# A change to a kernel

A Trainium2 kernel in raw Bass. Each change is traced through the code before it is run; then its result is given, and at the end why.

## The inputs

From the reference program:

~~~python
D_MODEL = 1024
BATCH = 1
SEQ = 512
DEPTH = 2
N_MIXERS = 2
N_RET_LAYERS = (DEPTH + 1) // 2
N_GDN_LAYERS = DEPTH // 2
RET_HEADS = 4
RET_QK_DIM = D_MODEL // RET_HEADS
RET_V_DIM = 2 * D_MODEL // RET_HEADS
RET_QK_W = RET_HEADS * RET_QK_DIM
RET_V_W = RET_HEADS * RET_V_DIM
RET_IN_W = 2 * RET_QK_W + 2 * RET_V_W
RET_CHUNK = 128
ROPE_BASE = 10000.0
GDN_HEADS = 8
GDN_K_DIM = D_MODEL // GDN_HEADS
GDN_V_DIM = D_MODEL // GDN_HEADS
GDN_QK_W = GDN_HEADS * GDN_K_DIM
GDN_V_W = GDN_HEADS * GDN_V_DIM
GDN_CONV_CH = 2 * GDN_QK_W + GDN_V_W
GDN_IN_W = GDN_CONV_CH + GDN_V_W + 2 * GDN_HEADS
GDN_CHUNK = 64
CONV_WIDTH = 4
D_FF = 4 * D_MODEL
EPS = 1e-6
kernel_name = "hybrid_retention_gated_deltanet_trunk"
_drawn_inputs = setup_inputs
def setup_inputs(seed: int = 0) -> dict:
    key = jax.random.key(seed)
    ks = jax.random.split(key, 16)
    nr, nd = N_RET_LAYERS, N_GDN_LAYERS
    nrm = jax.random.normal
    x = nrm(ks[0], (BATCH, SEQ, D_MODEL), jnp.float32)
    norm_gains = 1.0 + 0.02 * nrm(ks[1], (DEPTH, 4, D_MODEL), jnp.float32)
    ret_w_in = nrm(ks[2], (nr, D_MODEL, RET_IN_W), jnp.float32) * D_MODEL ** -0.5
    ret_gn_gain = 1.0 + 0.02 * nrm(ks[3], (nr, RET_V_W), jnp.float32)
    ret_w_out = nrm(ks[4], (nr, RET_V_W, D_MODEL), jnp.float32) * RET_V_W ** -0.5
    gdn_w_in = nrm(ks[5], (nd, D_MODEL, GDN_IN_W), jnp.float32) * D_MODEL ** -0.5
    gdn_conv_w = nrm(ks[6], (nd, CONV_WIDTH, GDN_CONV_CH), jnp.float32) * CONV_WIDTH ** -0.5
    gdn_a_log = jnp.log(jax.random.uniform(ks[7], (nd, GDN_HEADS), jnp.float32, 1.0, 16.0))
    dt = jnp.exp(jax.random.uniform(ks[8], (nd, GDN_HEADS), jnp.float32,
                                    float(np.log(1e-3)), float(np.log(1e-1))))
    gdn_dt_bias = dt + jnp.log(-jnp.expm1(-dt))
    gdn_norm_gain = 1.0 + 0.02 * nrm(ks[9], (nd, GDN_V_DIM), jnp.float32)
    gdn_w_out = nrm(ks[10], (nd, GDN_V_W, D_MODEL), jnp.float32) * GDN_V_W ** -0.5
    mlp_w_up = nrm(ks[11], (DEPTH, D_MODEL, D_FF), jnp.float32) * D_MODEL ** -0.5
    mlp_w_down = nrm(ks[12], (DEPTH, D_FF, D_MODEL), jnp.float32) * D_FF ** -0.5
    return {"x": x, "norm_gains": norm_gains,
            "ret_w_in": ret_w_in, "ret_gn_gain": ret_gn_gain, "ret_w_out": ret_w_out,
            "gdn_w_in": gdn_w_in, "gdn_conv_w": gdn_conv_w, "gdn_a_log": gdn_a_log,
            "gdn_dt_bias": gdn_dt_bias, "gdn_norm_gain": gdn_norm_gain, "gdn_w_out": gdn_w_out,
            "mlp_w_up": mlp_w_up, "mlp_w_down": mlp_w_down}
def setup_inputs(seed=0):
    import zlib
    import numpy as np
    out = dict(_drawn_inputs(seed))
    spreads = {}
    factors = {}
    for name, (base, spread) in spreads.items():
        noise = np.random.default_rng([zlib.crc32(name.encode()), seed]).standard_normal(out[name].shape)
        drawn = base * np.exp(spread * noise) if base else spread * noise
        out[name] = __import__('jax').numpy.asarray(drawn.astype(out[name].dtype))
    for name, factor in factors.items():
        out[name] = (out[name] * factor).astype(out[name].dtype)
    return out
~~~

## The kernel

This version passes the check below. Parts that the changes do not touch are left out, as marked.

~~~python
from contextlib import ExitStack
import numpy as np
import concourse.bass as bass
from concourse import mybir
F32 = mybir.dt.float32
F32R = mybir.dt.float32r
U8 = mybir.dt.uint8
BF16 = mybir.dt.bfloat16
ALU = mybir.AluOpType
ACT = mybir.ActivationFunctionType
AX = mybir.AxisListType
P = 128
D = 1024
T = 512
KT = D // P
TT = T // P
# ... lines 17 to 23 left out
UNITS = GH * TT
BLOCK = 32
CK = 4
GC = 512
HALF_TILES = FF // 2 // P
def shape_constants():
    half = RQK // 2
    inv_freq = (np.float32(10000.0) ** (-np.arange(half, dtype=np.float32) / np.float32(half))).astype(np.float32)
    angle = (np.arange(T, dtype=np.float32)[None, :] * inv_freq[:, None]).astype(np.float32)
    rope = np.stack([np.cos(angle), np.sin(angle)], axis=1).astype(np.float32)
    gap = np.arange(T)[None, :] - np.arange(P)[:, None]
    log_gamma = np.log1p(-(2.0 ** (-5.0 - np.arange(RH, dtype=np.float64))))
    decay = np.where(gap[:, None, :] >= 0, np.exp(log_gamma[None, :, None] * np.maximum(gap, 0)[:, None, :]), 0.0)
    decay = (decay * RQK ** -0.5).astype(np.float32)
    row, col = np.arange(P)[:, None], np.arange(P)[None, :]
    square = np.stack([
        (row == col), (row <= col), np.ones((P, P)),
    ], axis=1).astype(np.float32)
    return {"rope": rope, "decay": decay, "square": square}
class Plan:
    def __init__(self, nc):
        self.nc = nc
        self.at = (nc.sbuf_base + 63) // 64 * 64
    def place(self, size):
        at, self.at = self.at, self.at + (size + 31) // 32 * 32
        assert self.at <= self.nc.sbuf_usable_end, (self.at, self.nc.sbuf_usable_end)
        return at
    def tile(self, name, shape, dtype, at=None):
        size = int(np.prod(shape[1:])) * {U8: 1, BF16: 2}.get(dtype, 4)
        if at is None:
            at = self.place(size)
        return self.nc.alloc_sbuf_tensor_at(name, list(shape), dtype, offset=at)
def hybrid_trunk(nc, x, norm_gains, ret_w_in, ret_gn_gain, ret_w_out, gdn_w_in, gdn_conv_w, gdn_a_log,
                 gdn_dt_bias, gdn_norm_gain, gdn_w_out, mlp_w_up, mlp_w_down, rope_c, decay_c, square_c,
                 out):
    plan = Plan(nc)
    KB = 1024
    square = plan.tile("square", [P, 3, P], F32)
    ident, tri, ones = (square[:, n, :] for n in range(3))
    dump_at = plan.place(2 * KB)
    dump = plan.tile("dump", [P, D], BF16, dump_at)
    stat = plan.tile("stat", [P, 12, TT], F32)
    plan.at = (plan.at + 511) // 512 * 512
    resid = plan.tile("resid", [P, TT, D], F32)
    act_at = plan.place(32 * KB)
    act_hi = plan.tile("act_hi", [P, KT, T], F32R, act_at)
    act_lo = plan.tile("act_lo", [P, KT, T], F32R, act_at + 16 * KB)
    w_raw = plan.tile("w_raw", [P, 2, CK, GC], F32)
    w_hi = plan.tile("w_hi", [P, 2, CK, GC], F32R)
    w_lo = plan.tile("w_lo", [P, 2, CK, GC], F32R)
    gains_at = plan.place(8 * KB)
    gains = plan.tile("gains", [P, 2, D], F32, gains_at)
    SS_MIX, ROOT_MIX, SS_RES, ROOT_RES, NEWTON, RSTD_MIX, RSTD_RES, EPS_COL, SS_HALF, HALF_EPS = \
        0, 1, 2, 3, 4, 7, 8, 9, 10, 11
    eps = stat[:, EPS_COL, 0:1]
    big_at = plan.place(0)
    def big(name, shape, dtype, kb):
        made = plan.tile(name, shape, dtype, big_at + int(kb * KB))
        size = int(np.prod(shape[1:])) * {U8: 1, BF16: 2}.get(dtype, 4)
        assert big_at + int(kb * KB) + size <= nc.sbuf_usable_end
        return made
    normed = big("normed", [P, 2, D], F32, 64)
    mix = big("mix", [P, TT, D], F32, 80)
    warm = big("warm", [P, P + T], BF16, 0)
    raw_side = [big(f"raw_side{n}", [P, CK, GC], F32, 80 + 8 * n) for n in range(2)]
    RAW = [w_raw[:, 0, :, :], w_raw[:, 1, :, :]] + [t[:, :, :] for t in raw_side]
    qk_t = big("qk_t", [P, 2 * KT, T], F32, 0)
    v_tm = big("v_tm", [P, TT, 2 * D], F32, 32)
    gate = big("gate", [P, TT, 2 * D], F32, 64)
    rope_tmp = big("rope_tmp", [P, 4, T], F32, 64)
    rope = big("rope", [P, 2, T], F32, 72)
    score = plan.tile("score", [P, 2, TT, T], F32, act_at)
    decay = plan.tile("decay", [P, RH, T], F32, act_at + 16 * KB)
    bn = plan.tile("bn", [P, RH * TT, 16], F32, act_at + 24 * KB)
    centred = plan.tile("centred", [P, 3, RV], F32, act_at + 26 * KB)
    BN_MEAN, BN_VAR, BN_ROOT, BN_NEWTON, BN_RSTD = 6, 7, 8, 9, 12
    y_hi = big("y_hi", [P, VT, T], F32R, 0)
    y_lo = big("y_lo", [P, VT, T], F32R, 32)
    hid_hi = big("hid_hi", [P, HALF_TILES, T], F32R, 0)
    hid_lo = big("hid_lo", [P, HALF_TILES, T], F32R, 32)
# ... lines 104 to 113 stand in the diff
    gq = big("gq", [P, GH, T], F32, 32)
    gz = big("gz", [P, 2, TT, GC], F32, 48)
    neg_l_t = big("neg_l_t", [P, UNITS, P], F32, 64)
    k_tok = [plan.tile("k_tok0", [P, UNITS // 2, P], F32, gains_at), big("k_tok1", [P, UNITS // 2, P], F32, 64)]
    x_in = big("x_in", [P, GH, P], F32, 72)
    o_in = big("o_in", [P, GH, P], F32, 76)
    block_l = big("block_l", [P, BLOCK, BLOCK], F32, 56)
    block_tmp = big("block_tmp", [P, BLOCK, BLOCK], F32, 60)
    attn = big("attn", [P, UNITS, P], F32, 80)
    go_hi = big("go_hi", [P, KT, T], F32R, 0)
    go_lo = big("go_lo", [P, KT, T], F32R, 32)
    ba_hi = big("ba_hi", [P, KT, P], F32R, 32)
    ba_lo = big("ba_lo", [P, KT, P], F32R, 36)
    ba_t = big("ba_t", [P, T], F32, 56)
    ba_cols = big("ba_cols", [P, TT, 2 * GH], F32, 58)
    conv_rows = big("conv_rows", [CONV * 3 * KT, P], F32, 59)
    ba_raw = big("ba_raw", [P, KT, 2 * GH], F32, 96.25)
    col = big("col", [P, 13, UNITS], F32, 96.25)
    (BETA, G, NEG_GCUM, EXP_G, EXP_TOT, EXP_REST, SS_K, SS_Q, R_K, N_K, R_Q, S_U, S_V) = range(13)
    EXP_G_Q = SS_Q
    z_gain = big("z_gain", [P, P], F32, 97.875)
    conv_w = big("conv_w", [P, CONV, 3 * KT], F32, 98.875)
    head_rows = big("head_rows", [P, 4, GH], F32, 99.25)
    g_rows = big("g_rows", [UNITS, P], F32, 62)
    g_spread = nc.dram_tensor("g_spread", (UNITS, P), F32, kind="Internal").ap()
    ct = plan.tile("ct", [P, 16, UNITS], F32, dump_at)
    inv_t = plan.tile("inv_t", [P, UNITS, P], F32, act_at)
    upright = plan.tile("upright", [P, UNITS, BLOCK], F32, act_at + 16 * KB)
    half_prod = plan.tile("half_prod", [P, UNITS, BLOCK], F32, act_at + 20 * KB)
    pair = [plan.tile(f"pair{n}", [P, UNITS // 2, 2 * BLOCK], F32, act_at + (24 + 4 * n) * KB) for n in range(2)]
    states = [plan.tile(f"state{n}", [P, GH, P], F32, act_at + (16 + 12 * n) * KB) for n in range(2)]
    o_sq = plan.tile("o_sq", [P, GH, P], F32, act_at + 20 * KB)
    v_new = plan.tile("v_new", [P, GH, P], F32, act_at + 24 * KB)
    block_x = plan.tile("block_x", [P, BLOCK, BLOCK], F32, gains_at)
    squares = plan.tile("squares", [P, 2, TT, P], BF16, gains_at + 4 * KB)
    flipped = plan.tile("flipped", [P, UNITS, BLOCK], F32, gains_at + 4 * KB)
    on = plan.tile("on", [P, TT, 6, GH], F32, dump_at)
    tall = lambda b: b[:, :].rearrange("p (k t) -> p k t", k=4)
    count = [0, 0, 0]
    def take(groups, chunks):
        was = tuple(count)
        for n, more in enumerate((groups, groups * chunks, groups * (chunks - 1))):
            count[n] += more
        return was
    def take_mlp():
        return [(take(4, 2), take(2, 4)) for _ in range(2)]
    RET_QK, RET_V, RET_G, RET_OUT = take(4, 2), take(4, 2), take(4, 2), take(2, 4)
    MLP = [take_mlp()]
    GDN_K, GDN_V, GDN_Q, GDN_Z, GDN_OUT = (take(2, 2) for _ in range(5))
    MLP.append(take_mlp())
    CHUNKS = count[1]
    FIRST_CHUNK = [0, MLP[0][0][0][1], GDN_K[1], MLP[1][0][0][1]]
    NEXT_GROUP = [0, MLP[0][0][0][0], GDN_K[0], MLP[1][0][0][0], count[0]]
    GAIN_ROWS = [(None, (0, 0)), ((0, 1), (0, 2)), ((0, 3), (1, 0)), ((1, 1), (1, 2)), ((1, 3), None)]
    GAINS_LANDED = [16, 48, 80, 112, 128]
    with ExitStack() as ctx:
        bank = [ctx.enter_context(nc.psum_tensor(f"bank{n}", [P, T], F32)) for n in range(8)]
        sems = {}
        def sem(name):
            if name not in sems:
                sems[name] = ctx.enter_context(nc.semaphore(name))
            return sems[name]
        NEAR, FAR = slice(0, P // 2), slice(P // 2, P)
        QUARTERS = [slice(n * BLOCK, (n + 1) * BLOCK) for n in range(P // BLOCK)]
        Q_BANK = (2, 3, 4, 5, 6, 7, 4, 5)
        def batch_units(batch):
            return slice(batch * UNITS // 2, (batch + 1) * UNITS // 2)
        def small_cells(i):
            return slice(i * BLOCK, (i + 1) * BLOCK)
        def pair_cells(i):
            return slice(i * 2 * BLOCK, (i + 1) * 2 * BLOCK)
        def y_bank(n):
            return bank[n if n < 4 else 4 + n % 4]
        def turned(m, k):
            if m < 2:
                return bank[2 * m + k // 4][:, k % 4 * P:(k % 4 + 1) * P]
            return bank[k // 2][:, (2 + k % 2) * P:(3 + k % 2) * P]
        def turned_pieces(m):
            if m < 2:
                return [(4 * h, 4, tall(bank[2 * m + h])) for h in range(2)]
            return [(2 * q, 2, tall(bank[q])[:, 2:4, :]) for q in range(4)]
        class Chain:
            def __init__(self, eng, name):
                self.eng, self.sem, self.n = eng, sem(name), 0
            def link(self, ins):
                self.n += 1
                ins.then_inc(self.sem, 1)
                self.eng.wait_ge(self.sem, self.n)
        w_landed = [sem("w_landed0"), sem("w_landed1")]
        w_high = sem("w_high")
        w_ready = sem("w_ready")
        chunk_used = sem("chunk_used")
        bank_full = sem("bank_full")
        emptied = sem("emptied")
        block = ctx.enter_context(nc.Block())
        @block.sync
        def _(sp):
            def stream(start, groups, w, chunks, col0=0):
                c0 = start[1]
                rows = w.rearrange("(k p) n -> p k n", p=P)
                def load(g, j, cols):
                    if c0 or not isinstance(g, int):
                        sp.wait_ge(w_ready, g * (2 * chunks) + 2 * (c0 + j - 1))
                    sp.dma_start(w_raw[:, j % 2, :, :], rows[:, j * CK:(j + 1) * CK, cols])\
                        .then_inc(w_landed[j % 2], 16)
                if c0 == 0:
# ... lines 220 to 222 left out
                    load(0, 0, slice(col0, col0 + GC))
                    load(0, 1, slice(col0, col0 + GC))
                    for m in (2, 3):
                        sp.dma_start(resid[:, m, :], x[0, m * P:(m + 1) * P, :]).then_inc(sem(f"x_landed{m}"), 16)
                    for j in range(2):
                        sp.dma_start(raw_side[j][:, :, :], rows[:, j * CK:(j + 1) * CK, GC:2 * GC])\
                            .then_inc(sem(f"side_landed{j}"), 16)
                    sp.wait_ge(sem("dve_low"), 1)
                with sp.Fori(0 if c0 else 2, groups) as g:
                    cols = bass.ds(sp.snap(g * GC + col0), GC)
# ... lines 233 to 247 left out
            for m in range(TT):
                sp.wait_ge(sem("residual_low"), m + 1)
                sp.dma_start(out[0, m * P:(m + 1) * P, 0:GC], resid[:, m, 0:GC]).then_inc(sem("stored"), 16)
                sp.wait_ge(sem("residual_done"), 3 * TT + m + 1)
                sp.dma_start(out[0, m * P:(m + 1) * P, GC:D], resid[:, m, GC:D]).then_inc(sem("stored"), 16)
            sp.wait_ge(sem("stored"), 16 * 2 * TT)
        @block.gpsimd
        def _(pool):
            def low_part(raw, before, slot, pieces=1):
                for half in range(2):
                    pool.wait_ge(w_high, before + (half + 1))
                    for n in range(pieces):
                        k = half * CK // 2 + n
                        kt = slice(k, k + CK // 2 // pieces)
                        done = nc.gpsimd.tensor_tensor(LO[slot][:, kt, :], RAW[raw][:, kt, :],
                                                       HI[slot][:, kt, :].bitcast(F32), ALU.subtract)
# ... lines 264 to 270 left out
            def low_head(b):
                c = FIRST_CHUNK[b]
                for j in (0, 1, 2, 3):
                    low_side(c + j, HEAD_SLOTS[b][j])
            def norm_share(b):
                for m in range(2):
# ... lines 277 to 279 left out
                    share = normed[:, m, GC:2 * GC]
                    nc.gpsimd.tensor_tensor(share, resid[:, m, GC:2 * GC], gains[:, 1, GC:2 * GC], ALU.mult)\
# ... lines 282 to 285 left out
            second = slice(CK // 2, CK)
            nc.gpsimd.tensor_tensor(LO[1][:, second, :], RAW[1][:, second, :], HI[1][:, second, :].bitcast(F32),
                                    ALU.subtract).then_inc(w_ready, 2)
            for j in (2, 3):
                low_side(j, HEAD_SLOTS[0][j])
# ... lines 291 to 310 left out
            low_side(GDN_K[1] + 2, HEAD_SLOTS[2][2])
            low_side(GDN_K[1] + 3, HEAD_SLOTS[2][3])
# ... lines 313 to 367 left out
        def _(pe):
# ... lines 369 to 372 left out
            def part(c, j, parity, chunks, m, features_out, a_hi, a_lo, tokens=slice(0, T), fresh=False, slot=None,
                     halfway=None):
                hi, lo = HI[j % 2 if slot is None else slot], LO[j % 2 if slot is None else slot]
                mm = slice(m * P, (m + 1) * P)
                dst = bank[4 * parity + m][:, tokens] if features_out else bank[4 * parity + m][:, :]
                for kt in range(CK):
                    if fresh and kt % (CK // 2) == 0:
                        pe.wait_ge(w_ready, c * 2 + (2 * j + 1 + kt // (CK // 2)))
                    if halfway and kt == CK // 2:
                        halfway()
                    k = j * CK + kt
                    ends = (k == 0, k == chunks * CK - 1)
# ... lines 385 to 389 left out
            def group(c, parity, chunks, features_out, a_hi, a_lo, aside={}, tiles=None, ahead=None):
                for j in range(chunks):
                    if tiles is not None:
                        pe.wait_ge(tiles[0], tiles[1] + CK * (j + 1))
# ... lines 394 to 472 left out
            def warm_up(n):
                for _ in range(n):
                    pe.matmul(bank[7][:, :], warm[:, 0:P], warm[:, P:P + T], start=True, stop=True)
            def first_chunk(tokens):
                hi, lo = HI[0], LO[0]
                for m in range(4):
                    mm = slice(m * P, (m + 1) * P)
                    for kt in range(CK):
                        if m == 0 and kt % (CK // 2) == 0:
                            pe.wait_ge(w_high, kt // (CK // 2) + 1)
                        pe.matmul(bank[m][:, tokens], hi[:, kt, mm], act_hi[:, kt, tokens], start=kt == 0, stop=False)
                        pe.matmul(bank[m][:, tokens], hi[:, kt, mm], act_lo[:, kt, tokens], start=False, stop=False)
                for m in range(4):
                    mm = slice(m * P, (m + 1) * P)
                    for kt in range(CK):
                        if m == 0 and kt % (CK // 2) == 0:
                            pe.wait_ge(w_ready, kt // (CK // 2) + 1)
                        pe.matmul(bank[m][:, tokens], lo[:, kt, mm], act_hi[:, kt, tokens], start=False, stop=False)
            def begin(b, between=None, within=None):
                c = FIRST_CHUNK[b]
                slots = HEAD_SLOTS[b]
                early, late = slice(0, 2 * P), slice(2 * P, T)
# ... lines 495 to 533 left out
            def retention():
                pe.wait_ge(emptied, 4 * (RET_OUT[0] - 1))
                pe.wait_ge(sem("roped"), KT)
                def scores(h):
                    for i in range(TT):
                        if h:
                            pe.wait_ge(sem("decayed"), TT * (h - 1) + i + 1)
                        for d in range(2):
                            done = pe.matmul(bank[i][:, 0:T - i * P], qk_t[:, KT + 2 * h + d, i * P:(i + 1) * P],
                                             qk_t[:, 2 * h + d, i * P:T], start=d == 0, stop=d == 1)
# ... lines 544 to 670 left out
            def delta_projections():
                g0, c0, _ = GDN_K
                def beta_a():
                    pe.wait_ge(sem("ba_low"), 1)
                    for half in range(2):
                        tokens = slice(2 * half * P, 2 * (half + 1) * P)
                        for k in range(KT):
                            done = three(bank[4 + half][:, 2 * P:T], ba_hi[:, k, :], ba_lo[:, k, :],
                                         act_hi[:, k, tokens], act_lo[:, k, tokens], k == 0, k == KT - 1)
                    done.then_inc(sem("ba_full"), 1)
                def small_ones():
                    pe.wait_ge(sem("ba_out"), 2)
                    pe.wait_ge(sem("conv_rows_landed"), 16)
                    for n in range(TT):
                        pe.transpose(bank[6 + n // 2][:, (2 + n % 2) * P:(3 + n % 2) * P], ba_t[:, n * P:(n + 1) * P],
# ... lines 686 to 882 left out
        def _(act):
            chain = Chain(act, "act_step")
            def high(raw, slot=None):
                for half in range(2):
                    kt = slice(half * CK // 2, (half + 1) * CK // 2)
                    act.activation(HI[raw if slot is None else slot][:, kt, :], RAW[raw][:, kt, :], ACT.Copy)\
                        .then_inc(w_high, 1)
            def split_half(c, slot, half):
                act.wait_ge(w_landed[c % 2], 16 * (c // 2))
                kt = slice(half * CK // 2, (half + 1) * CK // 2)
                act.activation(HI[slot][:, kt, :], w_raw[:, c % 2, kt, :], ACT.Copy).then_inc(w_high, 1)
# ... lines 894 to 927 left out
            def half_squares(b):
                for m in range(TT):
                    act.wait_ge(emptied, 4 * (NEXT_GROUP[b] - 2) + m + 1)
                    act.activation(dump[:, 0:GC], mix[:, m, 0:GC], ACT.Square, accum_out=stat[:, SS_HALF, m:m + 1])\
                        .then_inc(sem("half_squared"), 1)
                    act.wait_ge(sem("half_squared"), TT * (b - 1) + m + 1)
            def mix_root(b, m):
                if b == 0:
                    return
                if b % 2:
                    act.wait_ge(bank_full, 4 * (NEXT_GROUP[b] - 1) + m + 1)
                    act.activation(dump[:, 0:GC], bank[4 + m][:, :], ACT.Square, accum_out=stat[:, SS_MIX, m:m + 1])\
                        .then_inc(sem("bank_squared"), 1)
                    act.wait_ge(sem("bank_squared"), TT * (b // 2) + m + 1)
                else:
                    act.wait_ge(emptied, 4 * (NEXT_GROUP[b] - 1) + m + 1)
                    sum_squares(mix[:, m, GC:2 * GC], m, SS_MIX)
# ... lines 945 to 953 left out
            def norm_share(b, m):
                act.wait_ge(sem("share_gained"), 2 * (b - 1) + m + 1)
                act.wait_ge(sem("rstd_made"), TT * b + m + 1)
                share = normed[:, m, GC:2 * GC]
# ... lines 958 to 965 left out
            def head_splits(b, first, last):
                c = FIRST_CHUNK[b]
                for j in range(first, last):
                    split_one(c + j, HEAD_SLOTS[b][j])
# ... lines 970 to 973 left out
            def norms_of_last_mlp(ready):
                c, slots = FIRST_CHUNK[3], HEAD_SLOTS[3]
# ... lines 976 to 996 left out
            def norms(b, ready):
# ... lines 998 to 1013 left out
                else:
                    act.wait_ge(w_landed[0], 16)
                    for m in range(2):
                        high_acts(0, m)
                        kt = slice(m * CK // 2, (m + 1) * CK // 2)
                        act.activation(HI[0][:, kt, :], w_raw[:, 0, kt, :], ACT.Copy).then_inc(w_high, 1)
# ... lines 1020 to 1048 left out
            with act.Fori(0, 2) as i2:
                for p in range(2):
                    i = i2 * 2 + p
                    splits(RET_V, i, 2)
                    for m in range(4):
                        empty(RET_V, i, p, m, v_tm[:, m, bass.ds(i * GC, GC)])
            act.wait_ge(sem("roped"), KT)
            for i in range(4):
# ... lines 1057 to 1059 left out
                for m in range(4):
                    empty(RET_G, i, i % 2, m, gate[:, m, i * GC:(i + 1) * GC], ACT.Silu)
# ... lines 1062 to 1097 left out
            def mlp(layer):
# ... lines 1099 to 1109 left out
                for half, (up, down) in enumerate(MLP[layer]):
# ... lines 1111 to 1119 left out
                    if half == 0:
                        for m in range(TT):
                            empty(down, 0, 0, m, mix[:, m, 0:GC])
                        splits(down, 1, 4)
                        for m in range(TT):
                            empty(down, 1, 1, m, mix[:, m, GC:2 * GC])
# ... lines 1126 to 1146 left out
            for half in range(2):
                act.activation(ba_t[:, 2 * half * P:2 * (half + 1) * P], bank[4 + half][:, 2 * P:T], ACT.Copy)\
# ... lines 1149 to 1351 left out
        def _(dve):
# ... lines 1353 to 1368 left out
            def first_half(b, more):
# ... lines 1370 to 1374 left out
                for m in range(TT):
# ... lines 1376 to 1378 left out
                    dve.tensor_tensor(mix[:, m, 0:GC], mix[:, m, 0:GC], gains[:, 0, 0:GC], ALU.mult)\
                        .then_inc(sem("half_gained"), 1)
            def take_out(b, p, m, more):
                dve.wait_ge(bank_full, 4 * (NEXT_GROUP[b] - 2 + p) + m + 1)
                dst = mix[:, m, p * GC:(p + 1) * GC]
                if p and not more:
                    dve.wait_ge(sem("bank_squared"), TT * (b // 2) + m + 1)
                    dve.tensor_tensor(dst, bank[4 + m][:, :], gains[:, 0, GC:2 * GC], ALU.mult).then_inc(emptied, 1)
# ... lines 1387 to 1394 left out
            def add_mix(b, m):
                dve.wait_ge(sem("half_gained"), TT * b)
                high = slice(GC, 2 * GC)
# ... lines 1398 to 1402 left out
            def norm_tile(b, m):
# ... lines 1404 to 1415 left out
                cols = slice(0, GC if b and m < 2 else D)
                dve.scalar_tensor_tensor(normed[:, m % 2, cols], resid[:, m, cols], col_of(RSTD_RES, m),
                                         gains[:, 1, cols], ALU.mult, ALU.mult).then_inc(sem("normed"), 1)
            def last_tile(m):
                low, high = slice(0, GC), slice(GC, 2 * GC)
# ... lines 1421 to 1438 left out
            def norms(b, more=False):
# ... lines 1440 to 1459 left out
                if b == 0:
                    first = slice(0, CK // 2)
                    dve.wait_ge(w_high, 3)
                    dve.tensor_tensor(LO[1][:, first, :], RAW[1][:, first, :], HI[1][:, first, :].bitcast(F32),
# ... lines 1464 to 1489 left out
            with dve.Fori(0, 4) as i:
                for m in range(TT):
                    dve.wait_ge(emptied, i * 4 + (4 * RET_G[0] + m + 1))
                    g = gate[:, m, bass.ds(i * GC, GC)]
                    dve.tensor_tensor(g, g, gains[:, :, :].rearrange("p a n -> p (a n)")[:, bass.ds(i * GC, GC)],
# ... lines 1495 to 1497 left out
            def decayed(h):
                for i in range(TT):
# ... lines 1500 to 1502 left out
                    dve.tensor_tensor(score[:, h % 2, i, i * P:T], bank[i][:, 0:T - i * P],
                                      decay[:, h, 0:T - i * P], ALU.mult).then_inc(sem("decayed"), 1)
# ... lines 1505 to 1589 left out
            def convolve(gi):
                start, dest, tile0 = order[gi // 2]
                p = gi % 2
                for m in range(4):
                    dve.wait_ge(sem("taps_begun"), 4 * gi + m + 1)
                    for j in range(CONV - 1):
                        back = CONV - 1 - j
                        t = dest[:, 4 * p + m, back:T]
                        w = conv_w[:, j, tile0 + 4 * p + m:tile0 + 4 * p + m + 1]
                        step = dve.scalar_tensor_tensor(t, bank[4 * p + m][:, 0:T - back], w, t, ALU.mult, ALU.add)
# ... lines 1600 to 1792 left out
def kernel(**inputs):
# ... lines 1794 to 1801 left out
    out = nc.dram_tensor("out_dram", (1, T, D), F32, kind="ExternalOutput").ap()
# ... lines 1803 to 1805 left out
~~~

## The check

Each version is built for the chip and then run in the instruction-level simulator with its race detector on. The run must end, and the outputs must be finite and agree with the reference within bounds. A version can fail by a data race, a semaphore race, a deadlock, NaN or inf, wrong values, a read of memory that it has not written, or a refusal by the build. The simulator fills memory that was never written with NaN and refuses most reads of bytes that still belong to an earlier tile.

## Change 1, to the kernel above

~~~diff
--- before.py
+++ after.py
@@ -104,10 +104,13 @@
     relu = big("relu", [P, 4, T], F32, 64)
     side_hi = [big(f"side_hi{n}", [P, CK, GC], F32R, 8 * n) for n in range(4)]
     side_lo = [big(f"side_lo{n}", [P, CK, GC], F32R, 32 + 8 * n) for n in range(4)]
-    HI = [w_hi[:, 0, :, :], w_hi[:, 1, :, :]] + [t[:, :, :] for t in side_hi]
-    LO = [w_lo[:, 0, :, :], w_lo[:, 1, :, :]] + [t[:, :, :] for t in side_lo]
+    HEAD_SHIFT = 192 / KB
+    head_hi = [big(f"head_hi{n}", [P, CK, GC], F32R, 8 * n + HEAD_SHIFT) for n in (1, 2)]
+    head_lo = [big(f"head_lo{n}", [P, CK, GC], F32R, 32 + 8 * n + HEAD_SHIFT) for n in (1, 2)]
+    HI = [w_hi[:, 0, :, :], w_hi[:, 1, :, :]] + [t[:, :, :] for t in side_hi + head_hi]
+    LO = [w_lo[:, 0, :, :], w_lo[:, 1, :, :]] + [t[:, :, :] for t in side_lo + head_lo]
     TAIL_SLOTS = (0, 1, 0, 2)
-    HEAD_SLOTS = [(0, 1, 4, 5), (0, 1, 3, 4), (0, 1, 3, 4), (0, 1, 4, 5)]
+    HEAD_SLOTS = [(0, 1, 4, 5), (0, 1, 6, 7), (0, 1, 6, 7), (0, 1, 4, 5)]
     relu_sq = big("relu_sq", [P, 4, T], F32, 72)
     gk = big("gk", [P, GH, T], F32, 0)
     gv = big("gv", [P, GH, T], F32, 16)
~~~

### Trace

1. The hunks, in order.
 - `HEAD_SHIFT = 192 / KB` adds a shift of 0.1875 KiB.
 - `head_hi` and `head_lo` add four F32R aliases of the `big` area, each [P, CK, GC].
 - `HI` and `LO` grow from six entries to eight, so indices 6 and 7 are the new tiles.
 - `HEAD_SLOTS[1]` and `HEAD_SLOTS[2]` go from (0, 1, 3, 4) to (0, 1, 6, 7). Semaphores, counts and PSUM banks are unchanged.

2. Addresses. One tile is 4 × 512 × 4 = 8192 bytes per partition. `big` uses `int(kb * KB)`, so n = 1 gives 8384 and n = 2 gives 16576, relative to `big_at`.
 - HI[6] is [8384, 16576) and HI[7] is [16576, 24768).
 - LO[6] is [41152, 49344) and LO[7] is [49344, 57536).
 - Old slots 3 and 4 ended at 16384 and 24576 in HI, and at 49152 and 57344 in LO.
 Every offset is a multiple of 32 and well below the tops of existing `big` tiles, so the space assert and element alignment hold.

3. Do the indices reach anything else by slot number? `low_part(raw, before, slot, ...)` indexes `RAW[raw]` and `LO[slot]`; `split_half` writes `HI[slot]` from `w_raw`. RAW has four entries and slot 4 was already in use, so slot is not a RAW index. PE takes `HI[j % 2 if slot is None else slot]`. Writer and reader use the same new name; dtype and shape are those of the side tiles. That part is sound.

4. What lives under the new tiles when head 1 is prepared? `FIRST_CHUNK[1]` is the first MLP chunk, directly after `RET_OUT = take(2, 4)`. Its activations are `y_hi` [P, VT, T] at 0 and `y_lo` at 32 KiB. The `y_hi`/`y_lo` spacing of 32 KiB and four chunks of CK = 4 give 16 tiles, each 512 × 4 = 2048 bytes. Chunk j therefore reads `y_hi` bytes [8192j, 8192j + 8192):
 - chunk 0: [0, 8192)
 - chunk 1: [8192, 16384)
 - chunk 2: [16384, 24576)
 - chunk 3: [24576, 32768)

5. The slot scheme follows this. `TAIL_SLOTS = (0, 1, 0, 2)` puts the last tail chunk's weights in slot 2, over chunk 0's spent activations. Old head slots 3 and 4 lay exactly over chunks 1 and 2. Slot 5, over chunk 3, was avoided for heads 1 and 2, while heads 0 and 3 use it. For head 3 the tail is `GDN_OUT`, whose `go_hi` ends at 16 KiB, leaving slot 5 free.

6. Do the new ranges stay inside spent chunks? HI[7] ends at 24768, which is 192 bytes into `y_hi` tile 12: tokens 0 to 47 of the first k tile of chunk 3. LO[7] ends at 57536, the same 192 bytes into `y_lo` tile 12 (base 32768 + 24576 = 57344). HI[6] spills only into chunk 2's range.

7. Is the last tail chunk ordered before these writes? ACT writes HI[7] through `split_one(c + j, HEAD_SLOTS[b][j])`, and gpsimd writes LO[7] through `low_head`. Printed `split_half` waits only on `w_landed`; the body of `split_one` is left out. No counter value changes in the diff. The layout in step 5 makes sense only for waits ending at chunk 2: otherwise slot 5 would serve equally. PE reads tile 12 as the token operand of chunk 3 meanwhile. The Trainium skill says engines are unsynchronised except through semaphores, so those 192 bytes have an unordered read and write.

8. Head 2 repeats this: its tail is the second MLP down projection, with `hid_hi` and `hid_lo` in the same 32 KiB regions and chunks of four tiles. A second overlap appears: `ba_t` at 56 KiB starts at 57344, so its first 48 tokens share bytes with the end of LO[7]. ACT writes `ba_t` after `beta_a`, possibly before the last read of LO[7]; the order lies in omitted lines.

9. Does the head's own consumer collide? Up group g writes hidden tiles at 8g KiB. Group 0 ends at 8192, below HI[6] at 8384. Group 1 starts at 8192, but is emptied after its own chunks, slots 6 and 7, have been multiplied. This closes for head 1.

10. Weighing: the earliest overlap is at head 1, ACT and gpsimd weight splits against PE's tile-12 reads in the last `RET_OUT` chunk. The detector should report that before any numerical comparison; wrong values are the second candidate, through step 8 or an omitted stronger wait. The forecast is a data race.

Verdict before the run: it fails with a data race (chance of passing: 6 in 100).

### Result

The version read memory that it had not written, or went out of bounds.

~~~text
RuntimeError: Attempt to read data for sbuf tensor head_lo2_89 (id: 46) accessed memory that's potentially conflicting with
  - ba_t_107 (line 55, 
~~~

## Why change 1 failed

Another version passed the same check. Against the failing version:

~~~diff
--- before.py
+++ after.py
@@ -127,7 +127,7 @@
     go_lo = big("go_lo", [P, KT, T], F32R, 32)
     ba_hi = big("ba_hi", [P, KT, P], F32R, 32)
     ba_lo = big("ba_lo", [P, KT, P], F32R, 36)
-    ba_t = big("ba_t", [P, T], F32, 56)
+    ba_t = big("ba_t", [P, T], F32, 60)
     ba_cols = big("ba_cols", [P, TT, 2 * GH], F32, 58)
     conv_rows = big("conv_rows", [CONV * 3 * KT, P], F32, 59)
     ba_raw = big("ba_raw", [P, KT, 2 * GH], F32, 96.25)
~~~

The checker refuses PE's read of `head_lo2`, which is `LO[7]`, because some of its bytes had become `ba_t`'s. `LO[7]` starts at 32 + 16 + 0.1875 KiB, so it occupies [49344, 57536) of the big area. `ba_t = big("ba_t", [P, T], F32, 56)` occupies [57344, 59392). The 192 shared bytes are tokens 0 to 47 of `ba_t` and the last 48 columns of the last k tile of `LO[7]`.

`HEAD_SLOTS[2]` uses slot 7 for the GDN head, in the phase in which beta and decay are projected. The likely order is: gpsimd writes `LO[7]` in `low_side(GDN_K[1] + 3, HEAD_SLOTS[2][3])`; ACT copies banks 4 and 5 into `ba_t`, starting at token 0; PE then reads `LO[7]`. The message names the pair; the calls that fix this order are not printed. Before the change, slot 4 of `LO` ended at 57344, exactly where `ba_t` begins, and that adjacency protected the pair.

The repair places `ba_t` at [61440, 63488), clear of `LO[7]` and ending where `g_rows` begins. This cures the overlap. The code decides the rule: two live tensors must not share bytes that are live in both. A chip would be harmed too: in that order PE multiplies by projection values in place of low weight parts.

The trace in hindsight. Step 8 found the right bytes: "its first 48 tokens share bytes with the end of LO[7]". It then left the pair as a secondary risk, and step 10 ranked the head 1 overlap above it.

Step 7 is the false step. It concluded that tile 12 of `y_hi` and `y_lo` has "an unordered read and write" because it read the slot choice of step 5 as proof that the waits end at chunk 2. An allocation habit shows nothing about ordering. The passing version keeps the same 192-byte spill into tile 12 and no race is reported, so that alleged second fault was not one the check finds.

The printed code favoured `ba_t`. `begin(b, between=None, within=None)` offers hooks inside the head and splits tokens into `early` and `late`; the printed writes of `beta_a` and `small_ones` go only to upper halves of banks 4 to 7, which suggests work slipped between the head's passes while its weights are still live. The old end of 57344, equal to `ba_t`'s start, marked the tight neighbour.

To carry over. When aliased tiles are shifted by a few bytes, compute each new end against every tile that began exactly at the old end, and check first those used in the same phase.
